# A change to a kernel

A Trainium2 kernel in raw Bass. Each change is traced through the code before it is run; then its result is given, and at the end why.

## The inputs

From the reference program:

~~~python
D_MODEL = 1024
BATCH = 1
SEQ = 512
DEPTH = 2
DEC_BATCH = 8
DEC_SEQ = 16
PAST_LEN = 256
CHUNK = 64
MIX_WIDTH = D_MODEL
RET_WIDTH = MIX_WIDTH // 2
CONV_WIDTH = MIX_WIDTH - RET_WIDTH
N_RET_HEADS = 4
RET_HEAD_DIM = RET_WIDTH // N_RET_HEADS
CONV_K = 3
D_FF = 4 * D_MODEL
ROPE_BASE = 10000.0
RMS_EPS = 1e-6
GN_EPS = 1e-5
IN_COLS = 4 * RET_WIDTH + 3 * CONV_WIDTH
SPLITS = [RET_WIDTH, 2 * RET_WIDTH, 3 * RET_WIDTH, 4 * RET_WIDTH,
          4 * RET_WIDTH + CONV_WIDTH, 4 * RET_WIDTH + 2 * CONV_WIDTH]
kernel_name = "hymba_retention_shortconv_stream_step"
_drawn_inputs = setup_inputs
def setup_inputs(seed: int = 0) -> dict:
    key = jax.random.key(seed)
    ks = jax.random.split(key, 13)
    f32 = jnp.float32
    nrm = jax.random.normal
    return {
        "x_prompt": nrm(ks[0], (BATCH, SEQ, D_MODEL), f32),
        "x_sample": nrm(ks[1], (DEC_BATCH, DEC_SEQ, D_MODEL), f32),
        "state_ret": 0.1 * nrm(ks[2], (DEPTH, DEC_BATCH, N_RET_HEADS, RET_HEAD_DIM, RET_HEAD_DIM), f32),
        "state_conv": nrm(ks[3], (DEPTH, DEC_BATCH, CONV_K - 1, CONV_WIDTH), f32),
        "ln1_w": 1.0 + 0.02 * nrm(ks[4], (DEPTH, D_MODEL), f32),
        "w_in": nrm(ks[5], (DEPTH, D_MODEL, IN_COLS), f32) * D_MODEL ** -0.5,
        "conv_w": nrm(ks[6], (DEPTH, CONV_WIDTH, CONV_K), f32) * CONV_K ** -0.5,
        "ret_norm_w": 1.0 + 0.02 * nrm(ks[7], (DEPTH, RET_WIDTH), f32),
        "w_out": nrm(ks[8], (DEPTH, MIX_WIDTH, D_MODEL), f32) * MIX_WIDTH ** -0.5,
        "ln2_w": 1.0 + 0.02 * nrm(ks[9], (DEPTH, D_MODEL), f32),
        "w_mlp_up": nrm(ks[10], (DEPTH, D_MODEL, D_FF), f32) * D_MODEL ** -0.5,
        "w_mlp_down": nrm(ks[11], (DEPTH, D_FF, D_MODEL), f32) * D_FF ** -0.5,
        "ln_f_w": 1.0 + 0.02 * nrm(ks[12], (D_MODEL,), f32),
    }
def setup_inputs(seed=0):
    import zlib
    import numpy as np
    out = dict(_drawn_inputs(seed))
    spreads = {}
    factors = {'ret_norm_w': 5.777, 'ln_f_w': 8.339, 'ln2_w': 3.457}
    for name, (base, spread) in spreads.items():
        noise = np.random.default_rng([zlib.crc32(name.encode()), seed]).standard_normal(out[name].shape)
        drawn = base * np.exp(spread * noise) if base else spread * noise
        out[name] = __import__('jax').numpy.asarray(drawn.astype(out[name].dtype))
    for name, factor in factors.items():
        out[name] = (out[name] * factor).astype(out[name].dtype)
    return out
~~~

## The kernel

This version passes the check below. Parts that the changes do not touch are left out, as marked.

~~~python
import math
import numpy as np
import concourse.bass as bass
from concourse import mybir
from contextlib import ExitStack
DEPTH, D, TOK, SEQ, NB, NS = 2, 1024, 640, 512, 8, 16
P = 128
NT = TOK // P
SAMPLE = NT - 1
KT = D // P
H, HD, RW, CW = 4, 128, 512, 512
FT = CW // P
HALF = TOK // 2
NBLK = 4 * D // 1024
# ... lines 15 to 18 left out
ORDER = [SAMPLE, 0, 1, 2, 3]
# ... lines 20 to 22 left out
GROUPS = ([("K", p) for p in range(NT)] + [("V", p) for p in range(NT)] + [("Q", p) for p in range(NT)]
          + [("G", t) for t in range(NT)]
# ... lines 25 to 27 left out
STAGE_START = [GROUP[x] for x in (("K", 0), ("V", 0), ("Q", 0), ("G", 0), ("B", 0, 0))]
# ... lines 29 to 32 left out
PIECES = 4
SCALAR_READS = "V"
B_BANKS = [0, 1, 7, 4, 5, 2, 3, 1]
MIX_SCALAR = [n for n, g in enumerate(GROUPS) if g[0] in SCALAR_READS]
MIX_VECTOR = [n for n, g in enumerate(GROUPS) if g[0] not in SCALAR_READS]
SCALAR_PER_LAYER = len(MIX_SCALAR)
VECTOR_PER_LAYER = len(MIX_VECTOR)
def made(chunk, half, piece=PIECES - 1):
    if isinstance(chunk, int) and chunk == 0:
        return half * PIECES + piece + 1
    return chunk * 2 + (half + 1 + 2 * (PIECES - 1))
PARTS = 2 * CHUNKS + 2 * (PIECES - 1)
TURNS = ([("n1", p, c) for p in range(NT) for c in range(2)] + [("k", p) for p in range(NT)]
         + [("q", p) for p in range(NT)] + [("o", t) for t in range(NT)] + [("past",), ("tail",)]
         + [("n2", p, c) for p in range(NT) for c in range(2)])
TURN = {x: n for n, x in enumerate(TURNS)}
SPLIT_TURNS = [n for n, x in enumerate(TURNS) if x[0] == "n1"
               or (x[0] == "n2" and (ORDER[x[1]] not in (2, 3) or x[2] == 1))]
def split_turns_to(n):
    return sum(m <= n for m in SPLIT_TURNS)
GAPS = {("Q", 2): [("S", 0)],
        ("Q", 3): [("S", 1), ("so", 0), ("sa", 0), ("sb", 0)],
        ("Q", 4): [("Y", 1), ("R", 1), ("so", 1), ("S", 2), ("sa", 1), ("sb", 1)],
        ("G", 0): [("Y", 2), ("R", 2), ("so", 2), ("S", 3), ("sa", 2), ("sb", 2)],
        ("G", 1): [("Y", 3), ("R", 3), ("so", 3), ("S", 4), ("sa", 3), ("sb", 3)],
        ("G", 2): [("Y", 4), ("R", 4)]}
SMALLS = [s for gap in GAPS.values() for s in gap]
# ... lines 60 to 66 stand in the diff
SAMPLE_PARTS = [1, 0, 2]
SAMPLE_PART = {B11: 0, B21: 1, SUM_1222: 0, B22: 2}
QUADS = 2 * NBLK + 2
OUT = -1
ITEMS = QUADS * PRODUCTS
SLOTS = [(0, 1, 3, 2), (3, 1, 2, 0), (2, 1, 0, 3)]
def slot_of(quad, name):
    return SLOTS[quad % 3][("11", "12", "21", "22").index(name)]
RAW_OF = {B11: "11", B21: "21", SUM_1112: "11", SUM_111222: "11", SUM_1222: "12", B22: "22", SUM_ALL: "11"}
SUMS = [(SUM_1112, 0), (SUM_1112, 1), (SUM_111222, 0), (SUM_111222, 1)]
BY_DMA = (2, SUM_1112)
def sums_to(quad, product, half):
    assert (quad, product) != BY_DMA
    skipped = 2 if (quad, product) > BY_DMA else 0
    return quad * len(SUMS) + SUMS.index((product, half)) + 1 - skipped
def up_item(b, i):
    return (2 * b + 2) * PRODUCTS + i
def down_item(b, i):
    return (2 * b + 3) * PRODUCTS + i
def mlp_steps():
    out = []
    for b in range(OUT, NBLK):
        for i in range(PRODUCTS):
            out += [("up", b, i, h) for h in range(2)]
        for i in range(PRODUCTS):
            if i in (SUM_1222, B22):
                out.append(("down sample", b, i))
# ... lines 94 to 121 left out
def program(nc, x_p, x_s, state_ret, state_conv, norm_rows, ln2_w, w_in, conv_w, ret_w, w_out, w_up, w_down,
            consts, y_p, y_s, new_ret_p, new_conv_p, new_ret_s, new_conv_s):
# ... lines 124 to 127 left out
    with ctx:
        KB = 1024
        at = [(nc.sbuf_base + 31) // 32 * 32]
# ... lines 131 to 140 left out
        x_wide = place("x", [P, NT, D + 2], f32)
        x, x_eps = x_wide[:, :, 0:D], x_wide[:, :, 0:D + 1]
# ... lines 143 to 161 left out
        squares_out = place("squares_out", [P, 2, D + 2], f32, inner_at)
# ... lines 163 to 182 left out
        xn_wide = place("xn", [P, 2, D + 2], f32, temp_at)
        xn = xn_wide[:, :, 0:D]
# ... lines 185 to 198 left out
        squares_2 = place("squares_2", [P, 2, D + 2], f32, norm_at + 20 * KB)
# ... lines 200 to 218 left out
        norm_row = place("norm_row", [P, D], f32)
# ... lines 220 to 226 left out
        y_right = place("y_right", [P, 2, D // 2], f32, norm_at)
# ... lines 228 to 261 left out
        def turned_in(what):
            return n2_bank[what[1]][what[2]] if what[0] == "n2" else turn_bank[TURN[what] % 2]
# ... lines 264 to 296 left out
            def at(self, layer, n):
                assert not isinstance(n, int) or n + self.start > 0
                return layer * self.per_layer + (n + self.start)
# ... lines 300 to 302 left out
        y_out = ctx.enter_context(nc.semaphore("y_out"))
        first_in = [ctx.enter_context(nc.semaphore(f"first_in{k}")) for k in range(PIECES)]
        raw_in = [Signal(f"raw_in{s}", 16 * CHUNKS) for s in range(2)]
        norm_row_in = Signal("norm_row_in", 32)
# ... lines 307 to 342 left out
        turned = Signal("turned", len(TURNS))
# ... lines 344 to 353 left out
        xn_ready = Signal("xn_ready", 2 * NT)
# ... lines 355 to 374 left out
        right_scaled = ctx.enter_context(nc.semaphore("right_scaled"))
# ... lines 376 to 393 left out
        def _(sp):
# ... lines 395 to 410 left out
            def load_norm_row(table, index):
                sp.dma_start(norm_row[:], table[bass.ds(index, 1), :].to_broadcast([P, D])).then_inc(
# ... lines 413 to 422 left out
            sp.dma_start(norm_row[:], norm_rows[0:1, :].to_broadcast([P, D])).then_inc(norm_row_in.sem, 16)
# ... lines 424 to 432 left out
            with sp.Fori(0, DEPTH) as layer:
# ... lines 434 to 462 left out
                sp.wait_ge(small_read.sem, small_read.at(layer, SMALL["R", 4] + 1))
# ... lines 464 to 473 left out
                sp.wait_ge(turn_read.sem, turn_read.at(layer, TURN["tail",] + 1))
                sp.dma_start(new_conv_p[bass.ds(layer, 1), 0].rearrange("l r c -> (l r) c"), conv_rows[0:2, :]
                             ).then_inc(layer_out.sem, 16)
                sp.dma_start(new_conv_s[bass.ds(layer, 1)].rearrange("l b r c -> (l b r) c"),
                             conv_rows[2:2 + 2 * NB, :]).then_inc(layer_out.sem, 16)
                for quad in range(2, QUADS):
                    refill(layer, quad, (B21, SUM_1222, B22, SUM_ALL))
                    if quad == 2:
                        sp.wait_ge(xn_ready.sem, xn_ready.at(layer, 2 * NT))
                        load_norm_row(norm_rows, layer + 1)
                sp.wait_ge(step_done.sem, step_done.at(layer, STEP["up", NBLK - 1, SUM_ALL, 1] + 1))
                settle(sp)
                with sp.If(layer < DEPTH - 1):
                    next_layer = nc.s_assert_within(
                        layer + 1, 0, DEPTH - 1,
                        skip_runtime_bounds_check_because="the branch is taken for layer < DEPTH - 1 only")
                    for half in range(2):
                        load_unit(next_layer, None, half, for_w_in, W_IN_ORDER[0])
                sp.wait_ge(layer_out.sem, layer_out.at(layer, 48))
                settle(sp)
                for i in range(2):
                    sp.wait_ge(state_out[i].sem, state_out[i].at(layer, 32))
                    settle(sp)
            for p in range(NT):
                t = ORDER[p]
                sp.wait_ge(xn_ready.sem, xn_ready.at(DEPTH, p + 1))
                dst = y_s.rearrange("b s d -> (b s) d") if t == SAMPLE else y_p[0, t * P:(t + 1) * P, :]
                if p < 3:
# ... lines 502 to 509 stand in the diff
            three = ((0, 0), (0, 1), (1, 0))
            norms = (norm_hi, norm_lo)
            pe.sem_inc(group_done.sem, 1)
            pe.sem_inc(step_done.sem, 1)
            pe.wait_ge(x_in[SAMPLE], 16)
            for _ in range(WARMING):
                pe.matmul(small_bank[2][:, 0:P], x[:, SAMPLE, 0:P], x[:, SAMPLE, 0:P], start=True, stop=True)
            pe.wait_ge(identity_in, 16)
            def wait_unit(layer, chunk, half, piece=PIECES - 1):
                pe.wait_ge(w_hi_ready.sem, w_hi_ready.at(layer, made(chunk, half, piece)))
                pe.wait_ge(w_lo_ready.sem, w_lo_ready.at(layer, made(chunk, half, piece)))
            def tokens_product(out, tile, act, k_of, w_of, before=None):
                ks = k_of
                for n, k in enumerate(ks):
                    if before:
                        before(n)
                    for m, (a, b) in enumerate(three):
                        mm = pe.matmul(out, act[a][:, k, norm_cols(tile)], w_of(b, n),
                                       start=(n == 0 and m == 0), stop=(n == len(ks) - 1 and m == 2))
                return mm
            def features_product(out, ft, half, chunk, ks):
                for k in ks:
                    for m, (a, b) in enumerate(three):
                        mm = pe.matmul(out, w_of(chunk, k // 4, a)[:, k % 4, ft * P:(ft + 1) * P],
                                       norms[b][:, k, half * HALF:(half + 1) * HALF],
                                       start=(k == 0 and m == 0), stop=(k == KT - 1 and m == 2), skip_group_check=True)
                return mm
            def turn(layer, what):
                n = TURN[what]
                kind = what[0]
                last = n - 2 if kind != "n2" else n - 4 if what[1] in (2, 4) else -1
                if last >= 0:
                    pe.wait_ge(turn_read.sem, turn_read.at(layer, last + 1))
                    if last in SPLIT_TURNS:
                        pe.wait_ge(turn_lo.sem, turn_lo.at(layer, split_turns_to(last)))
                out = turned_in(what)
                if kind in ("n1", "n2"):
                    p, c = what[1:]
                    if c == 0:
                        pe.wait_ge(xn_ready.sem, xn_ready.at(layer, NT * (kind == "n2") + p + 1))
                    src = [xn[:, p % 2, (4 * c + i) * P:(4 * c + i + 1) * P] for i in range(4)]
                elif kind == "k":
                    pe.wait_ge(k_rotated.sem, k_rotated.at(layer, what[1] + 1))
                    src = [k_rot[:, ORDER[what[1]], i * P:(i + 1) * P] for i in range(4)]
                elif kind == "q":
                    pe.wait_ge(q_rotated.sem, q_rotated.at(layer, what[1] + 1))
                    src = [q_rot[:, what[1] % 2, i * P:(i + 1) * P] for i in range(4)]
                elif kind == "o":
                    pe.wait_ge(o_gated.sem, o_gated.at(layer, what[1] + 1))
                    src = [o[:, what[1], i * P:(i + 1) * P] for i in range(4)]
                if kind == "past":
                    pe.wait_ge(past_in.sem, past_in.at(layer, 16))
                    settle(pe)
                    for i in range(FT):
                        mm = pe.transpose(out[:, i * 2 * NB:(i + 1) * 2 * NB], conv_rows[0:2 * NB, i * P:(i + 1) * P],
                                          identity[0:2 * NB, 0:2 * NB])
                elif kind == "tail":
                    pe.wait_ge(tail_ready.sem, tail_ready.at(layer, 1))
                    for i in range(FT):
                        mm = pe.transpose(out[0:2 + 2 * NB, i * P:(i + 1) * P], tail[:, i], identity)
                else:
                    for i in range(4):
                        mm = pe.transpose(out[:, i * P:(i + 1) * P], src[i], identity)
                mm.then_inc(turned.sem, 1)
            def small(layer, what):
# ... lines 575 to 584 left out
                if kind == "S":
                    pe.wait_ge(turn_read.sem, turn_read.at(layer, TURN["q", p] + 1))
# ... lines 587 to 617 left out
            for c in range(2):
                turn(0, ("n1", 0, c))
            with pe.Fori(0, DEPTH) as layer:
                for n, g in enumerate(GROUPS[:GROUP["B", 0, 0]]):
# ... lines 622 to 628 left out
                    def rows_there(c):
                        last = TURN["n1", g[1], c]
# ... lines 631 to 634 left out
                    def weights_there(k, first=(n == STAGE_START[chunk]), chunk=chunk, stage=stage):
                        if stage == "K" and k == KT // 2 and g[1] + 1 < NT:
                            for c in range(2):
                                turn(layer, ("n1", g[1] + 1, c))
# ... lines 639 to 644 left out
                    tile = g[1] if stage == "G" else ORDER[g[1]]
# ... lines 646 to 650 left out
                    for s in TURN_AFTER.get(g, []):
                        turn(layer, s)
# ... lines 653 to 670 left out
                def wait_input(i, h):
                    if i == B11:
                        last = TURN["n2", 2, 0]
                    elif i == B21:
                        last = TURN["n2", 3 + h, 1]
                    elif i == SUM_ALL:
                        last = TURN["n2", NT - 1, 1]
# ... lines 678 to 683 left out
                def wait_banks(b, i, h):
                    if b == OUT and i == B11:
                        pe.wait_ge(small_read.sem, small_read.at(layer, len(SMALLS)))
                        if h == 1:
                            pe.wait_ge(vector_read.sem, vector_read.at(layer, MIX_VECTOR.index(GROUP["G", 2]) + 1))
                    elif b == OUT and i == B21:
                        if h == 0:
                            pe.wait_ge(vector_read.sem, vector_read.at(layer, MIX_VECTOR.index(GROUP["G", 4]) + 1))
                        else:
                            pe.wait_ge(turn_read.sem, turn_read.at(layer, TURN["past",] + 1))
                    elif i == B11:
                        pe.wait_ge(x_added.sem, x_added.at(layer, x_adds_to(b - 1, B22, ("sample", 1)[h])))
                    elif i == B21:
                        pe.wait_ge(x_added.sem, x_added.at(layer, x_adds_to(b - 1, (SUM_ALL, B21)[h], 1)))
                    elif i in (SUM_111222, SUM_1222, B22):
                        read = {SUM_111222: B11, SUM_1222: SUM_111222, B22: SUM_1112}[i]
                        pe.wait_ge(product_copied.sem, product_copied.at(layer, copied_to(b, read, h)))
                    elif i in (SUM_1112, SUM_ALL):
                        read = {SUM_1112: B21, SUM_ALL: SUM_1222}[i]
                        pe.wait_ge(hidden_summed.sem, hidden_summed.at(layer, c_sums_to(b, read, h)))
                def turn_tile(p):
                    for c in range(2):
                        turn(layer, ("n2", p, c))
                def up(b):
                    for i in range(PRODUCTS):
                        for h in range(2):
                            wait_banks(b, i, h)
                            if b == 0:
                                wait_input(i, h)
# ... lines 713 to 719 stand in the diff
                                up_half(b, i, h, lambda: turn_tile(3))
                                turn_tile(4)
                            else:
                                up_half(b, i, h)
                def down_piece(b, i, h, pair):
                    item = down_item(b, i)
                    wait_item(item, h)
                    out = {B21: bank_b, SUM_1112: bank_c, B22: bank_c}.get(i, bank_a)[pair]
                    a_item = a_ring[:, (a_to(b, i) - 1) % 2]
                    for k in range(2):
                        for m, (a, c) in enumerate(three):
                            mm = pe.matmul(out[:], a_item[:, a, 2 * h + k, pair * P:(pair + 1) * P],
                                           item_half(item, h, c)[:, k],
                                           start=(i in (B11, B21, SUM_1112) and (h, k, m) == (0, 0, 0)),
                                           stop=(k == 1 and m == 2), skip_group_check=True)
                    mm.then_inc(step_done.sem, 1)
                def down_sample(b, i):
                    item = down_item(b, i)
                    wait_item(item, 1)
                    part = SAMPLE_PART[i]
                    pe.wait_ge(mid_lo.sem, mid_lo.at(layer, mid_to(b, part)))
                    for k in range(4):
                        for m, (a, c) in enumerate(three):
                            mm = pe.matmul(sample_bank[:], sample_mid[part][a][:, k],
                                           item_half(item, k // 2, c)[:, k % 2],
                                           start=(i in (B11, SUM_1222) and (k, m) == (0, 0)),
                                           stop=(k == 3 and m == 2), skip_group_check=True)
                    mm.then_inc(step_done.sem, 1)
                def down(b):
                    for i in range(PRODUCTS):
# ... lines 750 to 753 left out
                        for h in range(2):
                            for pair in range(2):
                                if h == 0:
                                    if pair == 0:
                                        pe.wait_ge(a_lo.sem, a_lo.at(layer, a_to(b, i)))
                                    if b == OUT and i in (B11, B21, SUM_1112):
# ... lines 760 to 762 left out
                                        elif i == B21:
                                            pe.wait_ge(turn_read.sem, turn_read.at(layer, TURN["tail",] + 1))
# ... lines 765 to 778 left out
                                if b == NBLK - 1 and i == SUM_ALL and (h, pair) == (0, 0):
                                    pe.wait_ge(x_added.sem, x_added.at(layer, x_adds_to(b, B21, 1)))
                                    with pe.If(layer < DEPTH - 1):
                                        for c in range(2):
                                            turn(layer + 1, ("n1", 0, c))
# ... lines 784 to 809 left out
                for n in range(3, 2 * FT):
                    free_bank(n)
                    b_product(n, range(KT))
                    for t in TURN_AFTER.get(("B", n // 2, n % 2), []):
                        turn(layer, t)
# ... lines 815 to 819 left out
        def _(act):
# ... lines 821 to 832 left out
            def square(layer, base, p, tile):
                if p >= 2 and base == 0:
                    act.wait_ge(turned.sem, turned.at(layer, TURN["n1", p - 2, 1] + 1))
                elif p >= 2:
                    act.wait_ge(squares.sem, squares.at(layer, NT + p - 1))
                nc.scalar.activation((squares_2 if base else xn_wide)[:, p % 2, 0:D + 1], x_eps[:, tile], ACT.Square,
# ... lines 839 to 849 left out
            def read_turn(layer, what):
                n = TURN[what]
                src, kind = turned_in(what), what[0]
                act.wait_ge(turned.sem, turned.at(layer, n + 1))
                if kind in ("n1", "n2"):
                    p, c = what[1:]
                    src = src[:].rearrange("p (k t) -> p k t", k=4)
                    if kind == "n2":
                        read_n2(layer, ORDER[p], c, src)
                        return
                    tile = ORDER[p]
                    dst = norm_hi[:, 4 * c:4 * c + 4, norm_cols(tile)]
                elif kind == "k":
                    dst, src = kT[:, ORDER[what[1]]].rearrange("p h t -> p (h t)"), src[:]
                elif kind == "q":
                    q = qT_s[:] if what[1] == 0 else qT_p[:, what[1] % 2]
                    dst, src = q.rearrange("p h t -> p (h t)"), src[:]
                elif kind == "o":
                    dst = hidden[:, 0, :, what[1] * P:(what[1] + 1) * P]
                    src = src[:].rearrange("p (k t) -> p k t", k=4)
                elif kind == "past":
                    for ft in range(FT):
                        to = u[:, ft, SEQ + 2:UPAD].rearrange("p (b s) -> p b s", b=NB)[:, :, 0:2]
                        of = src[:, ft * 2 * NB:(ft + 1) * 2 * NB].rearrange("p (b r) -> p b r", b=NB)
                        ins = nc.scalar.activation(to, of, ACT.Copy)
                    ins.then_inc(turn_read.sem, 1)
                    return
                else:
                    dst, src = conv_rows[0:2 + 2 * NB, :], src[0:2 + 2 * NB, :]
                nc.scalar.activation(dst, src, ACT.Copy).then_inc(turn_read.sem, 1)
# ... lines 880 to 894 left out
            read_turn(0, ("n1", 0, 0))
            split_piece(PIECES - 1)
            read_turn(0, ("n1", 0, 1))
# ... lines 898 to 900 left out
            for c in range(2):
                read_turn(0, ("n1", 1, c))
            act.wait_ge(x_in[ORDER[2]], 16)
            square(0, 0, 2, ORDER[2])
            with act.Fori(0, DEPTH) as layer:
                for p in range(2, NT):
# ... lines 907 to 910 left out
                    for c in range(2):
                        read_turn(layer, ("n1", p, c))
                split_unit(layer, 1, 1, 1)
                split_chunk(layer, 2, STAGE_START[1])
                for p in range(NT):
# ... lines 916 to 918 left out
                    read_turn(layer, ("k", p))
                split_chunk(layer, 3, STAGE_START[2])
                for p in range(4):
                    if p == 3:
                        act.wait_ge(small_done.sem, small_done.at(layer, SMALL["Y", 1] + 1))
                    read_turn(layer, ("q", p))
                def weight_half(item, h):
# ... lines 926 to 939 left out
                    elif item <= 2:
                        act.wait_ge(group_done.sem, group_done.at(layer, GROUP["G", NT - 1] + 1))
# ... lines 942 to 951 left out
                def copy_product(b, i, h):
# ... lines 953 to 962 left out
                    if b == OUT:
                        dst = {B11: c11, SUM_1112: h22, SUM_111222: h12}[i]
                    else:
                        dst = {B11: up11, SUM_1112: up22, SUM_111222: up12}[i]
                    nc.scalar.activation(halves(dst, h), src, ACT.Copy).then_inc(product_copied.sem, 1)
                def ch_hi_of(n):
                    act.wait_ge(ch_step.sem, ch_step.at(layer, (3, 6, 5, 8)[n]))
                    if n == 2:
                        act.wait_ge(step_done.sem, step_done.at(layer, STEP["up", OUT, B11, 1] + 1))
                    dst, src = ((ch_in[SUM_1112][0], ch_s1), (ch_in[SUM_111222][0], a11), (ch_in[SUM_1222][0], a21),
                                (ch_in[B22][0], ch_s4))[n]
                    nc.scalar.activation(dst[:], src[:], ACT.Copy).then_inc(ch_hi.sem, 1)
                def split_b(half):
                    act.wait_ge(raw_in[half].sem, raw_in[half].at(layer, 5 * 16))
                    act.wait_ge(step_done.sem, step_done.at(layer, STEP["up", OUT, (B22, SUM_ALL)[half], 1] + 1))
                    nc.scalar.activation(w_of(4, half, 0), w_raw[:, half], ACT.Copy).then_inc(w_hi_ready.sem, 1)
                for t in range(NT):
                    n = GROUP["G", t]
                    act.wait_ge(group_done.sem, group_done.at(layer, n + 1))
                    if t >= 2:
                        act.wait_ge(o_gated.sem, o_gated.at(layer, t - 1))
                    nc.scalar.activation(gate[:, (t + 1) % 2], mix_bank[n % 3][:], ACT.Sigmoid
                                         ).then_inc(sigmoid_ready.sem, 1)
                    if t == 0:
                        act.wait_ge(small_done.sem, small_done.at(layer, SMALL["Y", 2] + 1))
                        read_turn(layer, ("q", 4))
                    if t < 2:
                        weight_half(0, t)
                    if t == 3:
# ... lines 992 to 1002 stand in the diff
                ch_hi_of(1)
                read_turn(layer, ("o", 4))
                read_turn(layer, ("past",))
                copy_product(OUT, B11, 1)
                ch_hi_of(2)
                weight_half(3, 0)
                weight_half(3, 1)
                weight_half(4, 0)
                weight_half(4, 1)
                copy_product(OUT, SUM_1112, 0)
                copy_product(OUT, SUM_1112, 1)
                copy_product(OUT, SUM_111222, 0)
                ch_hi_of(3)
                weight_half(5, 0)
                copy_product(OUT, SUM_111222, 1)
                weight_half(5, 1)
                weight_half(6, 0)
                weight_half(6, 1)
                split_b(0)
                def first_tap(ft):
                    act.wait_ge(u_done.sem, u_done.at(layer, 2 + ft // 2))
                    if ft == 0:
                        act.wait_ge(layer_rows_in.sem, layer_rows_in.at(layer, 32))
                    if ft >= 2:
                        act.wait_ge(vector_read.sem, vector_read.at(
                            layer, MIX_VECTOR.index(GROUP["B", ft - 2, 1]) + 1))
                    nc.scalar.activation(z[:, ft % 2, 0:SEQ], u[:, ft, 0:SEQ], ACT.Copy,
# ... lines 1030 to 1083 left out
                def in_diff_hi_of(n):
                    if n == 0:
                        last = TURN["n2", NT - 1, 1]
                        act.wait_ge(turn_lo.sem, turn_lo.at(layer, split_turns_to(last)))
                        dst, src = mlp_in[SUM_1112][0], t_diff
                    else:
                        ready = (s2_ready, s3_ready, s4_ready)[n - 1]
                        act.wait_ge(ready.sem, ready.at(layer, 1))
                        dst, src = ((mlp_in[SUM_111222][0], s2_raw), (mlp_in[SUM_1222][0], t21),
                                    (mlp_in[B22][0], s4_raw))[n - 1]
                    nc.scalar.activation(dst[:], src[:], ACT.Copy, scale=1.0 if n else -1.0).then_inc(in_diff_hi.sem, 1)
                def read_tile(p):
                    for c in range(2):
                        read_turn(layer, ("n2", p, c))
                def up(b):
                    item = up_item(b, 0)
                    if b == 0:
# ... lines 1101 to 1104 left out
                        read_tile(3)
                        weight_half(item + 1, 1)
                        weight_half(item + 2, 0)
                        read_tile(4)
# ... lines 1109 to 1149 left out
                    a_item_hi(b, B21)
                    weight_half(item + 8, 0)
                def down(b):
                    item = down_item(b, 0)
                    if b != OUT:
                        last_half(b, 1)
                        mid_hi_of(b, 1)
                        mid_hi_of(b, 0)
                    weight_half(item + 1, 1)
                    a_item_hi(b, SUM_1112)
                    weight_half(item + 2, 0)
                    weight_half(item + 2, 1)
                    a_item_hi(b, SUM_111222)
                    mid_hi_of(b, 2)
                    weight_half(item + 3, 0)
                    weight_half(item + 3, 1)
                    weight_half(item + 4, 0)
                    weight_half(item + 4, 1)
                    a_item_hi(b, SUM_1222)
                    weight_half(item + 5, 0)
                    weight_half(item + 5, 1)
                    a_item_hi(b, B22)
                    weight_half(item + 6, 0)
                    weight_half(item + 6, 1)
                    a_item_hi(b, SUM_ALL)
                    if b == OUT:
                        out_square(0)
# ... lines 1177 to 1186 stand in the diff
                        weight_half(item + 8, 0)
                a_item_hi(OUT, B11)
                weight_half(PRODUCTS, 0)
                first_tap(2)
                weight_half(PRODUCTS, 1)
                first_tap(3)
                read_turn(layer, ("tail",))
                a_item_hi(OUT, B21)
                weight_half(PRODUCTS + 1, 0)
                mid_hi_of(OUT, 1)
                mid_hi_of(OUT, 0)
                down(OUT)
                for b in range(NBLK):
                    up(b)
                    down(b)
                for p in range(2):
                    act.wait_ge(x_added.sem, x_added.at(layer, x_adds_to(NBLK - 1, B22, ("sample", 0)[p])))
                    square(layer + 1, 0, p, ORDER[p])
                with act.If(layer < DEPTH - 1):
                    act.wait_ge(half_lo.sem, half_lo.at(layer, 2 * (ITEMS - 1)))
                    split_first(layer + 1, 0)
                    for c in range(2):
                        read_turn(layer + 1, ("n1", 0, c))
                    act.wait_ge(x_added.sem, x_added.at(layer, x_adds_to(NBLK - 1, B22, 1)))
                    square(layer + 1, 0, 2, ORDER[2])
                    act.wait_ge(half_lo.sem, half_lo.at(layer, 2 * ITEMS))
                    split_first(layer + 1, 1)
                    for c in range(2):
                        read_turn(layer + 1, ("n1", 1, c))
            act.wait_ge(x_added.sem, x_added.at(DEPTH - 1, x_adds_to(NBLK - 1, B22, 1)))
            nc.scalar.activation(squares_out[:, 0, 0:D + 1], x_eps[:, ORDER[2]], ACT.Square, scale=MEAN,
                                 accum_out=sums[:, 2:3]
                                 ).then_inc(squares.sem, 1)
            for p in (3, 4):
                nc.scalar.activation(squares_out[:, 1, 0:D // 2 + 1], x_eps[:, ORDER[p], D // 2:], ACT.Square, scale=MEAN,
                                     accum_out=right_sums[:, p - 3:p - 2]).then_inc(right_squares, 1)
                act.wait_ge(right_squares, p - 2)
            act.wait_ge(squares.sem, squares.at(DEPTH, 3))
            for p in (3, 4):
                act.wait_ge(x_added.sem, x_added.at(DEPTH - 1, x_adds_to(NBLK - 1, SUM_ALL, p - 3)))
                nc.scalar.activation(squares_out[:, 0, (p - 3) * (D // 2):(p - 2) * (D // 2)], x[:, ORDER[p], 0:D // 2],
                                     ACT.Square, scale=MEAN, accum_out=sums[:, p:p + 1]).then_inc(squares.sem, 1)
            for p in (3, 4):
                act.wait_ge(rstd_ready.sem, rstd_ready.at(DEPTH, p + 1))
# ... lines 1231 to 1236 stand in the diff
            nc.gpsimd.memset(x_wide[:, :, D:D + 1], math.sqrt(D * LN_EPS)).then_inc(half_ready, 1)
            pool.wait_ge(half_ready, 2)
            eps_n, turn_of = [0], [0]
            def rstd_of(out, tmp, src, scale, eps, done):
                settle(pool)
                nc.gpsimd.tensor_scalar(tmp, src, scale, eps, ALU.mult, ALU.add).then_inc(eps_step.sem, 1)
                eps_n[0] += 1
                pool.wait_ge(eps_step.sem, eps_step.at(turn_of[0], eps_n[0]))
                nc.gpsimd.tensor_tensor(out, tmp, minus_half[:, 0:tmp.shape[1]], ALU.pow).then_inc(done.sem, 1)
            def row_rstd(layer, base, p):
                pool.wait_ge(squares.sem, squares.at(layer, base + p + 1))
                settle(pool)
                nc.gpsimd.tensor_tensor(rstd[:, p:p + 1], sums[:, p:p + 1], minus_half[:, 0:1], ALU.pow
                                        ).then_inc(rstd_ready.sem, 1)
            def rotate(layer, stage, p, dst, done):
                pool.wait_ge(vector_read.sem, vector_read.at(layer, MIX_VECTOR.index(GROUP[stage, p]) + 1))
                a = dst.rearrange("p (h c f) -> p h c f", h=H, c=2)
                b = rope_tmp[:].rearrange("p (h c f) -> p h c f", h=H, c=2)
                nc.gpsimd.tensor_tensor(a[:, :, 0], a[:, :, 0], b[:, :, 1], ALU.subtract)
                nc.gpsimd.tensor_tensor(a[:, :, 1], a[:, :, 1], b[:, :, 0], ALU.add).then_inc(done.sem, 1)
            def decay_k(layer, p):
                if p == 0:
                    pool.wait_ge(consts_in, 16)
                pool.wait_ge(turned.sem, turned.at(layer, TURN["k", p] + 1))
                kk = k_rot[:, ORDER[p]].rearrange("p (h f) -> p h f", h=H)
                nc.gpsimd.tensor_tensor(kk, kk, k_decay[:, int(p == 0)].unsqueeze(2).to_broadcast([P, H, HD]),
                                        ALU.mult).then_inc(k_decayed.sem, 1)
            def spread_q(layer, h):
                pool.wait_ge(turn_read.sem, turn_read.at(layer, TURN["q", 0] + 1))
# ... lines 1266 to 1362 left out
        def _(dve):
# ... lines 1364 to 1387 left out
            def normalise_last(p, width=D):
# ... lines 1389 to 1393 left out
            def weigh_right():
                dve.wait_ge(norm_row_in.sem, norm_row_in.at(DEPTH, 16))
                for p in (3, 4):
                    nc.vector.tensor_tensor(y_right[:, p - 3], x[:, ORDER[p], D // 2:], norm_row[:, D // 2:], ALU.mult
# ... lines 1398 to 1407 left out
            def read_turn_lo(layer, what):
                n = TURN[what]
                src = turned_in(what)[:].rearrange("p (k t) -> p k t", k=4)
                if what[0] == "n2":
                    dve.wait_ge(turn_read.sem, turn_read.at(layer, n + 1))
                    read_n2_lo(ORDER[what[1]], what[2], src)
                    return
                p, c = what[1:]
                ks, tile = slice(4 * c, 4 * c + 4), ORDER[p]
                hi, lo = norm_hi, norm_lo
                cols = norm_cols(tile)
                dve.wait_ge(turn_read.sem, turn_read.at(layer, n + 1))
                nc.vector.tensor_tensor(lo[:, ks, cols], src, f(hi[:, ks, cols]), ALU.subtract
                                        ).then_inc(turn_lo.sem, 1)
            def wait_group(layer, n):
                dve.wait_ge(group_done.sem, group_done.at(layer, n + 1))
            def rope(layer, stage, p, dst, done):
# ... lines 1425 to 1429 left out
                if stage == "Q" and p >= 2:
                    dve.wait_ge(turned.sem, turned.at(layer, TURN["q", p - 2] + 1))
                tab = [cos_sin[:, ORDER[p], c].unsqueeze(1).to_broadcast([P, 2 * H, HD // 2]) for c in range(2)]
                nc.vector.tensor_tensor(dst.rearrange("p (h f) -> p h f", f=HD // 2), src, tab[0], ALU.mult)
# ... lines 1434 to 1459 left out
            def read_small(layer, what):
# ... lines 1461 to 1465 left out
                if kind == "S":
                    dst, mask = (scores_s, mask_s) if p == 0 else (scores_p, mask_p)
                    ins = nc.vector.tensor_tensor(dst[:].rearrange("p h t -> p (h t)"), src[:], mask, ALU.mult)
# ... lines 1469 to 1472 left out
                        dve.wait_ge(small_read.sem, small_read.at(layer, SMALL["R", p - 1] + 1))
# ... lines 1474 to 1493 left out
            def gate_o(layer, t):
                n = GROUP["G", t]
# ... lines 1496 to 1498 left out
            def finish_gate(layer, t):
                dve.wait_ge(vector_read.sem, vector_read.at(layer, MIX_VECTOR.index(GROUP["G", t]) + 1))
# ... lines 1501 to 1517 left out
            read_turn_lo(0, ("n1", 0, 0))
            split_first(0, 0, range(2, PIECES))
            read_turn_lo(0, ("n1", 0, 1))
            normalise(0, 0, 1, ORDER[1], 16)
            split_first(0, 1)
            for c in range(2):
                read_turn_lo(0, ("n1", 1, c))
            normalise(0, 0, 2, ORDER[2], 16)
            with dve.Fori(0, DEPTH) as layer:
                for p in range(NT):
                    if 1 < p + 1 < NT:
                        for c in range(2):
                            read_turn_lo(layer, ("n1", p + 1, c))
# ... lines 1531 to 1628 left out
                for s in GAPS["G", 0]:
# ... lines 1630 to 1635 left out
                for s in GAPS["G", 1]:
# ... lines 1637 to 1645 left out
                for s in GAPS["G", 2]:
# ... lines 1647 to 1712 left out
                def a_difference(b, i):
                    done = len(DIFFS) * (b + 1)
                    h11, h12, h21, h22 = [quarter_of(b, t, inner) for t in range(2) for inner in range(2)]
                    if i == SUM_1112:
                        if b == OUT:
                            dve.wait_ge(turn_read.sem, turn_read.at(layer, TURN["o", NT - 1] + 1))
# ... lines 1719 to 1751 left out
                def read_tile_lo(p):
                    for c in range(2):
                        read_turn_lo(layer, ("n2", p, c))
                def up(b):
# ... lines 1756 to 1758 left out
                    if b == 0:
# ... lines 1760 to 1763 left out
                        read_turn_lo(layer, ("n2", 3, 1))
                        weight_half(item + 1, 1)
                        read_turn_lo(layer, ("n2", 4, 1))
# ... lines 1767 to 1813 left out
                def down(b):
# ... lines 1815 to 1830 left out
                    sample_lo(b, 2)
                    a_item_lo(b, SUM_111222)
                    a_difference(b, B22)
                    weight_half(item + 3, 0)
                    weight_half(item + 3, 1)
                    add_to_x(layer, b, B21, "sample")
                    weight_half(item + 4, 0)
                    for p in range(2):
                        add_to_x(layer, b, B21, p)
                    weight_half(item + 4, 1)
                    for p in range(2):
                        add_to_x(layer, b, SUM_1112, p)
                    a_item_lo(b, SUM_1222)
                    for p in range(2):
                        add_to_x(layer, b, SUM_111222, p)
                    weight_half(item + 5, 0)
                    weight_half(item + 5, 1)
                    a_item_lo(b, B22)
                    weight_half(item + 6, 0)
                    for p in range(2):
                        add_to_x(layer, b, SUM_1222, p)
                    weight_half(item + 6, 1)
                    a_item_lo(b, SUM_ALL)
                    add_to_x(layer, b, B22, "sample")
                    if b == OUT:
                        add_to_x(layer, b, B22, 0)
                        normalise(layer, NT, 0, ORDER[0], 32)
# ... lines 1858 to 1865 stand in the diff
                    if b < NBLK - 1:
                        weight_half(item + 7, 0)
                        weight_sum(q + 1, SUM_1112, 0)
                    add_to_x(layer, b, B22, 0)
                    if b == NBLK - 1:
                        normalise(layer + 1, 0, 0, ORDER[0], 16)
                    add_to_x(layer, b, B22, 1)
                    if b < NBLK - 1:
                        weight_half(item + 7, 1)
                        weight_sum(q + 1, SUM_1112, 1)
                        weight_half(item + 8, 0)
                for ft in range(FT):
                    dve.wait_ge(tap0_ready.sem, tap0_ready.at(layer, ft + 1))
                    zp, zs = z[:, ft % 2, 0:SEQ], sample_cols(z[:, ft % 2, SEQ:TOK])
                    for tap in (1, 2):
                        w = conv_taps[:, ft, tap:tap + 1]
                        nc.vector.scalar_tensor_tensor(out=zp, in0=u[:, ft, tap:tap + SEQ], scalar=w, in1=zp,
                                                       op0=ALU.mult, op1=ALU.add)
                        nc.vector.scalar_tensor_tensor(out=zs, in0=u_sample(ft, tap), scalar=w, in1=zs,
                                                       op0=ALU.mult, op1=ALU.add).then_inc(tap_step.sem, 1)
                        dve.wait_ge(tap_step.sem, tap_step.at(layer, 2 * ft + tap))
                    for half in range(2):
                        n = GROUP["B", ft, half]
                        wait_group(layer, n)
                        of = bank[B_BANKS[n - GROUP["B", 0, 0]]]
                        for to, first, width in ((SEQ + 64 * half, (256, 0)[half], 64), (256 * half, (0, 64)[half], 256)):
                            ins = nc.vector.tensor_tensor(hidden[:, 1, ft, to:to + width], z[:, ft % 2, to:to + width],
# ... lines 1893 to 1911 left out
                with dve.If(layer < DEPTH - 1):
                    split_first(layer + 1, 0)
                    normalise(layer + 1, 0, 1, ORDER[1], 16)
                    for c in range(2):
                        read_turn_lo(layer + 1, ("n1", 0, c))
# ... lines 1917 to 1920 left out
                    for c in range(2):
                        read_turn_lo(layer + 1, ("n1", 1, c))
# ... lines 1923 to 1927 left out
            normalise_last(3, D // 2)
            normalise_last(4, D // 2)
# ... lines 1930 to 1948 left out
def kernel(**inputs):
# ... lines 1950 to 1958 left out
    outs = [("y_p", (1, SEQ, D)), ("y_s", (NB, NS, D)), ("ret_p", (DEPTH, 1, H, HD, HD)), ("conv_p", (DEPTH, 1, 2, CW)),
# ... lines 1960 to 1964 left out
~~~

## The check

Each version is built for the chip and then run in the instruction-level simulator with its race detector on. The run must end, and the outputs must be finite and agree with the reference within bounds. A version can fail by a data race, a semaphore race, a deadlock, NaN or inf, wrong values, a read of memory that it has not written, or a refusal by the build. The simulator fills memory that was never written with NaN and refuses most reads of bytes that still belong to an earlier tile.

## Change 1, to the kernel above

~~~diff
--- before.py
+++ after.py
@@ -60,7 +60,7 @@
 SMALL = {s: n for n, s in enumerate(SMALLS)}
 TURN_AFTER = {**{("V", p): [("k", p)] for p in range(NT)},
               ("Q", 1): [("q", 0)], ("Q", 2): [("q", 1)], ("Q", 3): [("q", 2)], ("Q", 4): [("q", 3)],
-              ("G", 0): [("q", 4)], ("G", 3): [("o", 0), ("o", 1)], ("G", 4): [("o", 2), ("o", 3)],
+              ("G", 0): [("q", 4)], ("G", 3): [("o", 0), ("o", 1)],
               ("B", 2, 1): [("tail",)]}
 PRODUCTS = 7
 B11, B21, SUM_1112, SUM_111222, SUM_1222, B22, SUM_ALL = range(PRODUCTS)
@@ -502,8 +502,6 @@
                     sp.dma_start(dst, xn[:, p] if p < 2 else x[:, t]).then_inc(y_out, 16)
                 else:
                     sp.dma_start(dst[:, 0:D // 2], x[:, t, 0:D // 2]).then_inc(y_out, 16)
-                    sp.wait_ge(right_scaled, p - 2)
-                    sp.dma_start(dst[:, D // 2:], y_right[:, p - 3]).then_inc(y_out, 16)
             sp.wait_ge(y_out, 16 * (NT + 2))
         @block.tensor
         def _(pe):
@@ -713,7 +711,10 @@
                             if b == OUT and i in DIFFS and h == 0:
                                 n = (SUM_1112, SUM_111222, SUM_1222, B22).index(i)
                                 pe.wait_ge(ch_lo.sem, ch_lo.at(layer, n + 1))
-                            if b == OUT and i == B21 and h == 0:
+                            if b == OUT and (i, h) == (B11, 1):
+                                turn(layer, ("o", 2))
+                                turn(layer, ("o", 3))
+                            if b == OUT and (i, h) == (B21, 0):
                                 turn(layer, ("o", 4))
                                 turn(layer, ("past",))
                             if b == 0 and i == B11 and h == 1:
@@ -992,11 +993,11 @@
                         act.wait_ge(small_read.sem, small_read.at(layer, len(SMALLS)))
                         for s in range(2):
                             read_turn(layer, ("o", s))
-                for s in range(2, 4):
-                    read_turn(layer, ("o", s))
                 weight_half(1, 0)
                 ch_hi_of(0)
                 weight_half(1, 1)
+                read_turn(layer, ("o", 2))
+                read_turn(layer, ("o", 3))
                 weight_half(2, 0)
                 copy_product(OUT, B11, 0)
                 weight_half(2, 1)
@@ -1177,10 +1178,9 @@
                         weight_half(item + 7, 0)
                         out_square(1)
                         out_square(2)
-                        read_tile(0)
+                        for p in range(3):
+                            read_tile(p)
                         weight_half(item + 7, 1)
-                        read_tile(1)
-                        read_tile(2)
                     elif b < NBLK - 1:
                         weight_half(item + 7, 0)
                         weight_half(item + 7, 1)
@@ -1231,6 +1231,9 @@
                 act.wait_ge(right_weighted, p - 2)
                 nc.scalar.activation(y_right[:, p - 3], y_right[:, p - 3], ACT.Copy, scale=rstd[:, p:p + 1]
                                      ).then_inc(right_scaled, 1)
+                t = ORDER[p]
+                act.wait_ge(right_scaled, p - 2)
+                act.dma_start(y_p[0, t * P:(t + 1) * P, D // 2:], y_right[:, p - 3]).then_inc(y_out, 16)
         @block.gpsimd
         def _(pool):
             nc.gpsimd.memset(minus_half[:], -0.5).then_inc(half_ready, 1)
@@ -1858,8 +1861,9 @@
                         add_to_x(layer, b, B22, 1)
                         weight_half(item + 7, 0)
                         normalise(layer, NT, 1, ORDER[1], 32)
-                        read_tile_lo(0)
+                        read_turn_lo(layer, ("n2", 0, 0))
                         normalise(layer, NT, 2, ORDER[2], 32)
+                        read_turn_lo(layer, ("n2", 0, 1))
                         read_tile_lo(1)
                         read_tile_lo(2)
                         return
~~~

### Trace

1. The hunks, in order.
 - `TURN_AFTER`: the ("G", 4) entry with o2 and o3 goes.
 - SP tail: the `right_scaled` wait and the right-half DMA to `dst` go.
 - PE `up`: o2 and o3 are turned before OUT/B11/h=1. The B21 test is only respelled.
 - ACT: the reads of o2 and o3 move behind `weight_half(1, 1)`.
 - ACT `down(OUT)`: `read_tile(1)` and `read_tile(2)` move ahead of `weight_half(item + 7, 1)`.
 - ACT tail: a `right_scaled` wait and a DMA of `y_right` incrementing `y_out`.
 - DVE `down(OUT)`: the lo read of ("n2", 0, 1) moves behind `normalise(layer, NT, 2, ...)`.

2. Numbers of the turns. n1 is 0-9, k 10-14, q 15-19, o 20-24, past 25, tail 26, n2 27-36. PE's order must follow these because `turned` and `turn_read` are counted. After the change, o0 and o1 follow G3; o2 and o3 follow B11/h=0; o4 and past precede B21/h=0; tail follows B(2,1). The order is 20, 21, 22, 23, 24, 25, unbroken. ACT reads o0 and o1 at t == 3, then 22, 23, then o4 and past after `ch_hi_of(1)`. Each count still names the right turn.

3. Turn banks. o2 (22) uses turn bank 0 and waits `turn_read` to 21, that is o0 read. o3 (23) uses bank 1 and waits to 22, o1 read. o4 waits to 23, o2 read; past waits to 24, o3 read. None of turns 20-23 is in `SPLIT_TURNS`, so no lo reader is involved. Each overwrite therefore has its reader's completion in front.

4. Could B11 results already sit in a turn bank when o2 lands? `wait_banks` for OUT/B11 waits for `small_read` and, at h=1, `vector_read` of G2. G groups are numbers 15-19, so G2 is 17 and 17 % 3 = 2: mix bank 2. The turn bank is first claimed at B21/h=1, under `TURN["past",] + 1`. The old code also turned o4 in bank 0 and past in bank 1 after all of B11, while B11 was still waiting for `copy_product`. B11 thus does not live in either turn bank by the printed waits, though the bank table itself is left out.

5. Did B11/h=0 lean on waits that went with the removed turns after G4? Those waits were `turn_read` for o0 and o1, and `o_gated` to 3 and 4. Its banks are covered by `small_read` to `len(SMALLS)`. B11/h=1 has its own G2 wait, and B21/h=0 its own G4 wait, which covers mix banks 0 and 1. The B11 product reads norms and weight items, not `o` or `hidden`. No printed B11 operand needs the removed waits.

6. Cycle test around B11.
 - PE at o2 needs `o_gated` 3 and o0 read. ACT reads o0 at t == 3, after `small_read`, all of which PE issued by G2.
 - PE at o3 needs `o_gated` 4, a result of G3.
 - ACT meanwhile runs `weight_half(1, 0)`. For `item <= 2` the printed wait is `group_done` for G4, issued by PE before B11.
 - `ch_hi_of(0)` waits `ch_step` 3; only n == 2 adds a wait on `step_done` for B11/h=1, and that comes after the o2/o3 reads.
 - ACT then waits for turned 23 and 24, which PE supplies without any item 1 weight.
 - PE at B21/h=0 needs o2 read for o4, and ACT has it after `weight_half(1, 1)`, the very item B21 uses.
 The chain goes forward. `copy_product(OUT, B11, 0)` still follows B11/h=0 on PE. Whether DVE waits for an o2/o3 turn before `ch_step` 3 stands in left-out lines; the printed wait of that kind is for o4 in `a_difference`, which is still later.

7. Do `o[:, 2]` and `o[:, 3]` survive longer? `o` is indexed by t, five slots, so later gates do not reuse them. `o[:, 4]` already lasted until B21/h=0. Aliasing placements of `o` are left out and cannot be judged. For `hidden[:, 0]`, the printed consumer in `a_difference` waits for o4's read, and in-order ACT completion behind the semaphore count includes o2 and o3.

8. ACT in `down(OUT)`: item is 7, so item + 7 is 14, the first up item of block 0. Tiles 1 and 2 are now read before half 1 of item 14 is made. Would their turns wait for that half? PE's B11 of block 0 waits for `TURN["n2", 2, 0]` read, and tile 3 is turned inside its h=1 product. Tiles 0 to 2 are thus turned at or before h=0, which needs half 0 only; ACT makes half 0 before `out_square(1)`. DVE has no half 1 of item 14 ahead of `read_tile_lo(2)`; its call for that follows the `return`. This cycle does not form. The place of PE's `turn_tile(2)` is left out, but B11/h=0 needs its c=0 turn.

9. DVE: `normalise(layer, NT, 2, ...)` writes xn slot 0, after tile 0 was turned. Does that need the lo read of ("n2", 0, 1)? Turns of tile 0 have last = -1, so PE waits for no lo. Squares and rstd come from ACT and Pool: `out_square(2)` precedes `read_tile(0)`. So normalise 2 can finish first. Then turn ("n2", 2, 0), number 31, waits for turn 27: `turn_lo` to 11, made before normalise 2. Number 32 waits for 28: `turn_lo` to 12, made right after normalise 2. The bank of (0, 1) holds its data until both readers are done. The order of lo increments stays 27, 28, 29..., so counts match. Does overwriting xn slot 0 harm the lo read? It takes `src` from the PSUM bank and not from xn.

10. Squares scratch: `squares_2` lies at norm_at + 20 KiB. `out_square(1)` and `(2)` still precede all n2 reads on ACT, and each DVE lo read waits for a `turn_read` past them. That relative order is unaltered.

11. Output tail. For p = 3, t = 2: ACT scales `y_right[:, 0]`, increments `right_scaled` to 1 and waits for 1 before the DMA. For p = 4, t = 3: slot 1, value 2. The wait makes the activation complete before the DMA is issued, which queue order alone would not. Destination `y_p[0, t*P:(t+1)*P, D//2:]` is [128, 512], as is the source, fp32 both sides. ACT is a legal HWDGE issuer per the Trainium skill's DMA page, and no cast or transpose is involved.

12. `y_out`: SP issues three whole tiles and two left halves, 5 x 16 = 80; ACT adds 32, total 112. SP's only wait is 16 * 7 = 112, the full sum, so mixed partial increments from two queues cannot satisfy it early. The left and right halves are disjoint in DRAM. `y_right` slots 0 and 1 are separate, so scaling slot 1 during DMA 0 does not touch its source.

13. Weighing. No printed line gives a failure. The riskiest move is the later turning of o2 and o3 between two B11 halves; `turn_read.at(layer, last + 1)` closes its banks and the `group_done` wait of items up to 2 keeps ACT moving. The residual risk is a left-out alias or DVE wait. The forecast is that the check passes.

Verdict before the run: it passes the check (chance of passing: 84 in 100).

### Result

The version failed with a data race.

~~~text
RaceCondition: Single-core race (core 0)
WRITE(xn_76) without proper synchronization with prior op READ(xn_76) which is PE instruction #1434, but this WRITE is only synchronized with PE instructions through #1433.
Prior Instruction I-2787 :  PE Matmult out=[dt.float32@pair3_set+512:[[1024, 128], [1, 128]]] in=[dt.float32@const_124_set:[[1816, 128], [1, 128]], dt.float32@xn_76_set+512:[[2052, 128], [1, 128]]] start_tensor_calc=True stop_tensor_calc=True is_transpose=True tile_size=(128, 128) tile_position=(0, 0) 
Current Instruction I-9114 : DVE TensorScalarPtr wait:S[norm_row_in]>=R[DVE_tmp_8482] out=[dt.float32@xn_76_set:[[2052, 128], [1, 1024]]] in=[dt.float32@x_49_set+1026:[[5130, 128], [1, 1024]], dt.float32@rstd_127_set+2:[[5, 128], [1, 1]], dt.float32@norm_row_123_set:[[1024, 128], [1, 1024]]] op0=AluOpType.mult reverse0=False op1=AluOpType.mult reverse1=False apply_transpose=False is_tensor_scalar_addr=False is_scalar_tensor_tensor=True is_tensor_tensor_scan=False negate_second_output=False  update:S[xn_ready]++1
~~~

## Trying a fix

The WRITE is DVE's `normalise(layer, NT, 2, ORDER[2], 32)`: `rstd` offset 2, `x` offset 1026 (tile 1), output `xn` slot 0. The unordered READ, PE #1434, transposes `xn` at 512: ("n2", 0, 1) with i = 0. DVE is ordered only through #1433, likely the last transpose of ("n2", 0, 0). Formerly `read_tile_lo(0)` waited on `turn_read` of both halves, and ACT's reads wait on `turned`; so slot 0 was free. The change moved the second lo read behind the normalise. Step 9 checked the lo reader's PSUM source but missed PE's read of `xn`. The repair must order the overwrite after turn 28. A DVE wait on `turned` does that and keeps the moved read. Tiles 1 and 2 keep whole lo reads, so no other printed normalise lost its guard.

~~~diff
--- before.py
+++ after.py
@@ -1863,4 +1863,5 @@
                         normalise(layer, NT, 1, ORDER[1], 32)
                         read_turn_lo(layer, ("n2", 0, 0))
+                        dve.wait_ge(turned.sem, turned.at(layer, TURN["n2", 0, 1] + 1))
                         normalise(layer, NT, 2, ORDER[2], 32)
                         read_turn_lo(layer, ("n2", 0, 1))
~~~

The wait covers all four transposes of ("n2", 0, 1), because `turned` is incremented by the last and PE completes matmuls in order. It adds no increment or count. Turn 28 needs no lo read, and the old code waited on its ACT read at this place, a stronger condition, so a new cycle is unlikely. The remaining risk is a fault hidden later, in ACT's output DMA or the reordered tile reads. Passing is likely. Chance of passing: 88 in 100.

The patched version passed the check.

The run confirms that the wait on `turned` closes the reported race and that the check finds no second fault behind it; the patched version was not run on a chip. The patch cures the fault. It adds only the order that the overwrite needs and keeps all of the change: the second lo read still follows the normalise, which now waits for PE's transposes but not for ACT's read of ("n2", 0, 1).

## Why change 1 failed

The deciding rule is in the Trainium skill's architecture page: engines run in parallel and are ordered only through semaphores, so unsynchronised access to the same memory is a real hazard. Before the change, the wait inside the second lo read protected `xn` slot 0 from the overwrite, although that lo read never touches `xn`. A chip is therefore exposed: a delayed transpose would read tile 1's values. How often that happens was not run.

The trace in hindsight. Step 9 went wrong. It says the normalise "writes xn slot 0, after tile 0 was turned", and takes that order as fact. PE, which reads the slot, was never tested against the write.

The printed code shows the gap. In `turn`, `src = [xn[:, p % 2, (4 * c + i) * P:(4 * c + i + 1) * P] for i in range(4)]` makes each c a separate half of the slot. In `read_turn_lo`, the wait is `turn_read.at(layer, n + 1)`, for its own turn. With (0, 1) moved below, the last wait on a turn that DVE has in print before the write covers turn 27, not 28. The squares and rstd chain that step 9 lists concerns `x`, not these transposes. The bodies of `normalise` and `out_square` are not printed, but the race shows that no wait in them orders the write after these transposes.

Step 13 repeats the error: its "No printed line gives a failure" is false, and the riskiest move was this reordering on DVE, not the turning of o2 and o3. The patched version keeps that turning and passes.

In step 8, DVE's call for half 1 of item 14 is not a printed line: the `weight_half(item + 7, 1)` below the `return` runs only for the other blocks, where `item + 7` is not 14. The cycle that step 8 tests did not form in the patched run.

The turn numbers of step 2, the sum of step 12 and the `turn_lo` values 11 and 12 recount correctly.

To carry over. When an instruction that carries a semaphore wait is moved below another on the same engine, list what that wait protected besides its own operand. Here the wait on the second half's turn also held back the overwrite of `xn` slot 0 until PE had read it.
